# A change to a kernel

A Trainium2 kernel in Tile. Each change is traced through the code before it is run; then its result is given, and at the end why.

## The inputs

From the reference program:

~~~python
D_MODEL = 2048
BATCH = 1
SEQ = 512
DEPTH = 1
N_MIXERS = 4
PLE_DIM = 256
EPS = 1e-6
BLOCK = 128
SWA_HEADS = 32
SWA_KV_HEADS = 4
SWA_HEAD_DIM = 64
SWA_GROUP = SWA_HEADS // SWA_KV_HEADS
SWA_WIDTH = SWA_HEADS * SWA_HEAD_DIM
SWA_KV_WIDTH = SWA_KV_HEADS * SWA_HEAD_DIM
WINDOW = 128
REL_BUCKETS = 32
REL_MAX_DIST = 128
CONV_WIDTH = D_MODEL
CONV_TAPS = 3
SSM_WIDTH = D_MODEL
SSM_GROUP = 16
SSM_STATE = 64
SSM_GROUPS = SSM_WIDTH // SSM_GROUP
DT_MIN = 1e-3
DT_MAX = 1e-1
FOX_HEADS = 32
FOX_HEAD_DIM = 64
FOX_WIDTH = FOX_HEADS * FOX_HEAD_DIM
kernel_name = 'hybrid_swa_conv_s5_fox_trunk'
~~~

The reference program's inputs, by name, type and shape:

~~~text
x: float32 [1, 512, 2048]
p: float32 [1, 1, 512, 256]
norm_g: float32 [1, 2048]
final_g: float32 [2048]
rel_bias: float32 [32, 32]
swa_w_in: float32 [1, 2048, 4608]
swa_w_out: float32 [1, 2048, 2048]
swa_sinks: float32 [1, 32]
conv_w_in: float32 [0, 2048, 8192]
conv_kernel: float32 [0, 3, 2048]
conv_w_out: float32 [0, 2048, 2048]
ssm_w_in: float32 [0, 2048, 4096]
ssm_lam_re: float32 [0, 128, 64]
ssm_lam_im: float32 [0, 128, 64]
ssm_log_dt: float32 [0, 128]
ssm_b_re: float32 [0, 128, 64, 16]
ssm_b_im: float32 [0, 128, 64, 16]
ssm_c_re: float32 [0, 128, 16, 64]
ssm_c_im: float32 [0, 128, 16, 64]
ssm_d: float32 [0, 2048]
ssm_w_glu: float32 [0, 2048, 4096]
ssm_b_glu: float32 [0, 4096]
ssm_w_out: float32 [0, 2048, 2048]
fox_w_in: float32 [0, 2048, 8192]
fox_w_fg: float32 [0, 2048, 32]
fox_b_fg: float32 [0, 32]
fox_w_out: float32 [0, 2048, 2048]
ple_proj: float32 [1, 256, 2048]
ple_norm: float32 [1, 2048]
ple_gate: float32 [1, 2048, 2048]
~~~

## The kernel

This version passes the check below. Parts that the changes do not touch are left out, as marked.

~~~python
from contextlib import ExitStack
from functools import partial as partial_of
import numpy as np
import concourse.bass as bass
import concourse.tile as tile
from concourse import mybir
from concourse._compat import with_exitstack
F32 = mybir.dt.float32
F32R = mybir.dt.float32r
AF = mybir.ActivationFunctionType
ALU = mybir.AluOpType
AX = mybir.AxisListType
PSUM = bass.MemoryType.PSUM
D = 2048
S = 512
P = 128
KC = D // P
NB = S // P
HEADS = 32
KVH = 4
HD = 64
PAIRS = HEADS // 2
TWOS = PAIRS // 2
HB = P // 2
UNITS = S // HB
QB = P // 4
KEYS = P + QB
BUCKETS = 32
MAX_DIST = 128
WINDOW = 128
PLE = 256
EPS = 1e-6
MASKED = -3.0e38
TOEP = 384
WARM = 24
XW = S + 1 + 768
def bucket_of(dist):
    exact = BUCKETS // 2
    d = np.maximum(dist, 1).astype(np.float32)
    large = exact + (
        np.log(d / exact) / np.log(MAX_DIST / exact) * (BUCKETS - exact)
    ).astype(np.int32)
    large = np.minimum(large, BUCKETS - 1)
    return np.where(dist < exact, dist, large).astype(np.int32)
@with_exitstack
def trunk_kernel(ctx: ExitStack, tc: tile.TileContext, a: dict):
    nc = tc.nc
    def pool(name, bufs=1, **kw):
        return ctx.enter_context(tc.tile_pool(name=name, bufs=bufs, **kw))
# ... lines 50 to 53 left out
    others = {"s": banks_s.enter_context(tc.tile_pool(name="psum_s", bufs=2, space=PSUM))}
    pn = const.tile([P, KC], F32, name="pn")
# ... lines 56 to 59 left out
    more = mid.enter_context(tc.tile_pool(name="more", bufs=KC // 2))
    def quarter(name):
        return whole.tile([P, 4, S], F32, tag="quarter", name=name)
    def bank(name, tag):
        return others.get(tag, psum).tile([P, 512], F32, tag=tag, name=name)
    WE = 1024
    class Weights:
        def __init__(self, ahead):
            self.srcs, self.ahead, self.raw, self.made = [], ahead, [], []
            self.todo, self.asked, self.apart = [], 0, False
        def add(self, src):
            self.srcs.append(src)
        def load(self, upto):
            for i in range(len(self.raw), upto):
                self.raw.append(wpool.tile([P, WE], F32, tag="wraw", name=f"wraw{i}"))
                nc.sync.dma_start(self.raw[i], self.srcs[i])
        def _make(self, i):
            self.load(min(i + 2, len(self.srcs)))
            raw = self.raw[i]
            hi = wpool.tile([P, WE], F32R, tag="whi", name=f"whi{i}")
            lo = wpool.tile([P, WE], F32R, tag="wlo", name=f"wlo{i}")
            nc.scalar.copy(hi, raw)
            nc.vector.tensor_sub(lo, raw, hi.bitcast(F32))
            self.made.append(tuple(t.rearrange("p (k c) -> p k c", k=8) for t in (hi, lo)))
        def get(self, i):
            while self.asked <= min(i + self.ahead, len(self.srcs) - 1):
                self.todo.append(partial_of(self._make, self.asked))
                self.asked += 1
            while self.todo and not (self.apart and i < len(self.made)):
                self.todo.pop(0)()
            return self.made[i]
    W = Weights(ahead=2)
    def mm3(ps, sh, sl, mh, ml, first, last, more=False):
        nc.tensor.matmul(ps, sh, mh, start=first, stop=False, skip_group_check=more)
        nc.tensor.matmul(ps, sh, ml, start=False, stop=False, skip_group_check=more)
        nc.tensor.matmul(ps, sl, mh, start=False, stop=last, skip_group_check=more)
    sinkb = const.tile([P, TWOS], F32, name="sinkb")
    warm = const.tile([P, 1], F32, tag="one", name="warm")
# ... lines 98 to 113 left out
    rstd1 = const.tile([P, NB], F32, name="rstd1")
    ssq1 = const.tile([P, NB], F32, tag="sums", name="ssq1")
    def run(gen):
        for _ in gen:
            pass
    def rsqrt_mean(out, ssq, n, nm):
        w = out.shape[-1]
        of = nm if w == 1 else "r"
        ms, rt, y, t = (
            const.tile([P, 1 if w == 1 else NB], F32, tag=f"{v}_{of}", name=f"{v}_{nm}")[:, :w]
# ... lines 124 to 144 left out
    kvq = mid.enter_context(tc.tile_pool(name="kvq", bufs=1))
    rb = kvq.tile([P, S], F32, name="rb")
    pre = ExitStack()
    start_pool = pre.enter_context(tc.tile_pool(name="start", bufs=3))
    front = ExitStack()
    for k in range(KC):
# ... lines 151 to 156 left out
        both = start_pool.tile([P, 2 * 768], F32R, tag="w0s", name=f"w0s{k}")
        high_at, low_at = {512: 0, 0: 256, 256: 512}, {256: 768, 0: 1024, 512: 1280}
        def part_of(at, c, n=256):
            return both[:, at[c] : at[c] + n]
        def two_of(at):
            return both[:, min(at[0], at[256]) : max(at[0], at[256]) + 256].rearrange("p (n c) -> p n c", n=2)
        half = S // 2
        xw = start_pool.tile([P, XW], F32, tag="xw", name=f"xw{k}")
# ... lines 165 to 171 left out
        h = room.tile([P, S], F32R, tag="ah", name=f"xh{k}")
        l = room.tile([P, S], F32R, tag="al", name=f"xl{k}")
        h2, l2 = (v.rearrange("p (n c) -> p n c", n=2) for v in (h, l))
        def high(n=slice(0, 2)):
            nc.scalar.mul(h2[:, n], xr[:, n], g1)
        def low(n=slice(0, 2)):
            nc.vector.scalar_tensor_tensor(
                out=l2[:, n], in0=xr[:, n], scalar=g1, in1=h2[:, n].bitcast(F32), op0=ALU.mult, op1=ALU.subtract
            )
        def weights(c, n, cast):
            src = xw[:, w_at[c] : w_at[c] + n]
            to, rest = part_of(high_at, c, n), part_of(low_at, c) if n == 256 else two_of(low_at)[:, ::-1]
            cast(to, src)
            if n > 256:
                src, to = src.rearrange("p (n c) -> p n c", n=2), two_of(high_at)
            nc.vector.tensor_sub(rest, src, to.bitcast(F32))
        if k == 0:
            first, second = slice(0, 1), slice(1, 2)
# ... lines 190 to 251 left out
    Q = {}
    def evac_q(c, ps, to=None):
        to = ps if to is None else to
        d, u = divmod(c, 2)
        if u == 0:
            Q[d] = kvq.tile([P, S // QB, 4, QB], F32R, tag="q", name=f"q{d}", bufs=2)
        halves = slice(0, 64), slice(64, 128)
        def scaled():
            nc.vector.scalar_tensor_tensor(out=to, in0=ps, scalar=HD ** -0.5, in1=rb, op0=ALU.mult, op1=ALU.mult)
        def split(low):
            for e in range(2):
                src = to[halves[e]].rearrange("p (s q) -> p s q", q=QB)
                hi, lo = Q[d][halves[e], :, 2 * u + e], Q[d][halves[1 - e], :, 2 * u + e]
                if low:
                    nc.vector.tensor_sub(lo, src, hi.bitcast(F32))
                else:
                    nc.scalar.copy(hi, src)
# ... lines 269 to 279 left out
    both_kt = kvq.tile([P, 2, S], F32, name="kt")
    kt = [both_kt[:, t] for t in range(2)]
    K = {}
    def make_key(h):
        t, e = divmod(h, 2)
        k = K[h] = kvq.tile([P, S // QB, 2, QB], F32R, tag="k", name=f"k{h}", bufs=2)
        same = slice(64 * e, 64 * e + 64)
        def part(low):
            src = kt[t][same].rearrange("p (j k) -> p j k", k=QB)
            for o in (slice(0, 64), slice(64, 128)):
                if low:
                    nc.vector.tensor_sub(k[o, :, 1], src, k[same, :, 0].bitcast(F32))
                else:
                    nc.scalar.copy(k[o, :, 0], src)
        return partial_of(part, False), partial_of(part, True)
    heads = lambda v: v.rearrange("p (h d) -> p h d", h=KVH)
    V = [kvq.tile([P, KVH, 2, HD], F32R, name=f"V{t}") for t in range(NB)]
    def split(dst, v):
        return (
            lambda: nc.scalar.copy(dst[:, :, 0, :], heads(v)),
            lambda: nc.vector.tensor_sub(dst[:, :, 1, :], heads(v), dst[:, :, 0, :].bitcast(F32)),
        )
# ... lines 302 to 329 left out
    spsum = mid.enter_context(tc.tile_pool(name="psum_w", bufs=1, space=PSUM))
    operands = mid.enter_context(tc.tile_pool(name="operands", bufs=1, reuse_waits="tile"))
    apool = mid.enter_context(tc.tile_pool(name="attn", bufs=1, reuse_waits="tile"))
    U, T, PT, O, gates, biases = {}, {}, {}, {}, {}, {}
    DV = operands.tile([P, NB - 1, 2, KVH * 2 * HD], F32R, name="DV")
    twice = operands.tile([P, KVH * 2 * HD], F32R, name="twice")
    def spread_first():
        src = V[0][:HB].rearrange("p h l d -> p (h l d)").bitcast(F32)
        for o in range(2):
            nc.sync.dma_start(twice[HB * o : HB * o + HB].bitcast(F32), src)
    diffs = {}
    def make_diff(n):
        if n == 1:
            diffs["all"] = quarter("diffs").rearrange("p k t -> p (k t)")
        w = KVH * HD
        v = values[0] if n == 3 else diffs["all"][:, 3 * S + (n - 1) * w : 3 * S + n * w]
        lower, upper = slice(0, HB), slice(HB, P)
        nc.gpsimd.tensor_sub(v[lower], values[n][lower], values[n - 1][lower])
        nc.gpsimd.tensor_sub(v[upper], values[n - 1][upper], values[n][upper])
        dst = diffs["all"][:, (n - 1) * S : n * S].bitcast(F32R)
        diffs[n] = split(dst.rearrange("p (h l d) -> p h l d", h=KVH, l=2), v)
    def spread_diff(n):
        src = diffs["all"][:, (n - 1) * S : n * S]
        for b in range(2):
            for o in range(2):
                nc.sync.dma_start(DV[HB * o : HB * o + HB, n - 1, b].bitcast(F32), src[HB * b : HB * b + HB])
    def first_chores(i, step):
        if step == 0 and i < NB - 1:
            make_diff(i + 1)
        if step == 0 and i == 1:
            spread_first()
        if step and 1 <= i < NB:
            diffs[i][step - 1]()
        if step == 2 and 1 <= i - 1 < NB:
            spread_diff(i - 1)
        if step and 1 <= i - 2 < NB:
            split(V[i - 2], values[i - 2])[step - 1]()
    def load_bias(d):
        biases[d] = apool.tile([P, KEYS], F32, tag="bias", name=f"bias{d}", bufs=2)
        for h in range(4):
            src = bass.AP(
                tensor=tdram.tensor, offset=tdram.offset + (4 * d + h) * TOEP + P - QB, ap=[[1, QB], [1, KEYS]]
            )
            nc.sync.dma_start(biases[d][QB * h : QB * h + QB], src)
    def scores(i):
# ... lines 375 to 378 left out
        s_ps = spsum.tile([P, 2, S], F32, tag="w", name=f"s{i}")
# ... lines 380 to 384 left out
        W = KEYS + 2
        t = apool.tile([P, 2, W], F32, tag="t", name=f"t{i}", bufs=3)
        at = t[:, 0, 0:1]
        def two(of, stride, n):
            return bass.AP(tensor=at.tensor, offset=at.offset + of, ap=[at.ap[0], [stride, 2], [1, n]])
        def by_block(out, u, n):
            of = s_ps[:, u, : 2 * n].rearrange("p (j l k) -> p l j k", l=2, k=QB)
            return out.rearrange("p (j k) -> p j k", k=QB), of[:, 0], of[:, 1]
# ... lines 393 to 419 left out
        sm = apool.tile([P, 24], F32, tag="sm", name=f"sm{i}", bufs=4)
# ... lines 421 to 432 left out
        if not v:
            T[a] = operands.tile([P, 512], F32, tag="turned", name=f"turned{a}", bufs=2)
        to = T[a].rearrange("p (j v u q) -> p v u j q", j=4, v=2, u=2)[:, v]
        for u in range(2):
            out, src = to[:, u], pr[u].rearrange("p (j q) -> p j q", q=QB)
            if g == 0:
                out = to[:, 1, 2 * u : 2 * u + 2]
            if late and (g + u) % 2:
                out, src = (w.rearrange("p (x y) q -> p x y q", x=2) for w in (out, src))
# ... lines 442 to 444 left out
    def within(v, a):
        return v[:, :, QB if a % (UNITS // 2) == 0 else 0 :]
    def send(a):
        apart_of[a] = tc.dram_tile([P, 512], F32, name=f"turned_of{a}")
        nc.scalar.dma_start(*(within(v.rearrange("p (j x) -> p j x", j=4), a) for v in (apart_of[a], T.pop(a))))
    def fetch(a):
        back[a] = operands.tile([P, 512], F32, tag="back", name=f"back{a}", bufs=2)
        src = apart_of.pop(a).rearrange("(h k) (j x) -> j k h x", h=4, j=4)
        for j in range(4):
            to = back[a][QB * j : QB * j + QB].rearrange("p (h x) -> p h x", h=4)
            nc.sync.dma_start(within(to, a), within(src[j], a))
    def turn(i):
        g = i % UNITS
        a, v = divmod(i, 2)
        src = back[a].rearrange("p (h v x) -> p v h x", h=4, v=2)[:, v]
        r = operands.tile([P, 2, 256], F32R, tag="r", name=f"r{i}", bufs=2)
# ... lines 461 to 475 left out
        if g >= 2:
            own = operands.tile([P, 2, 256], F32R, tag="own", name=f"own{i}", bufs=2)
# ... lines 478 to 485 left out
        yield
        if own is not None:
            here, there = slice(HB, P), slice(0, HB)
            if g % 2 == 0:
                here, there = there, here
            nc.scalar.copy(own[there, 0], own[here, 1].bitcast(F32))
    def weigh(i):
# ... lines 493 to 496 left out
        if g == 0:
            U[d] = both_kt if d == 6 else apool.tile([P, 2, S], F32, tag="u", name=f"u{d}", bufs=2)
# ... lines 499 to 505 left out
        for low in range(2 if g else 0):
            nc.tensor.matmul(out, first, r[:, low], start=low == 0, stop=own is None and low == 1)
        if own is not None:
            nc.tensor.matmul(
                out, DV[:, n - 1, b, kv * 2 * HD : (kv + 1) * 2 * HD], own[:, 0], start=False, stop=True
            )
        yield
        if b:
            dst = U[d][:, :, n * P : (n + 1) * P].rearrange("p u (b q) -> p b u q", b=2)
            lower, upper = slice(0, 64), slice(64, 128)
            tmp = apool.tile([P, 2, 2, HB], F32, tag="tmp", name=f"tmp_{i}", bufs=1)
# ... lines 517 to 527 left out
    def gate_value(c):
        src = gates[c // 4][:, c % 4, :]
        nc.vector.scalar_tensor_tensor(
            out=src, in0=src, scalar=0.5, in1=U[c // 2][:, c % 2], op0=ALU.mult, op1=ALU.mult
        )
    def open_gate(c, ps):
        x = gates[c // 4][:, c % 4, :]
        def opened():
            nc.vector.scalar_tensor_tensor(out=x, in0=ps, scalar=1.0, in1=x, op0=ALU.add, op1=ALU.mult)
            open_gates.add(c)
            if c in weighed:
                idle.append(partial_of(gate_value, c))
        return (
            lambda: nc.vector.tensor_mul(x, ps, rb),
            lambda: nc.scalar.activation(ps, x, AF.Tanh, scale=0.5),
            opened,
        )
    def blk(t):
        return slice(t * P, (t + 1) * P)
    rooms = []
    ORDER_OUT, ORDER_PLE = (1, 7, 6, 5, 3, 2, 4), (1, 7, 2, 6, 5, 3, 4)
    summed, copies, adds = {}, [], []
    def block(nm, r, c, jj, m):
        r = r if nm == "w_out" else 3 - r
        return a[nm][2 * (c - 1) + jj, 4 * (r - 1) + m]
    SUMS = [("w_out", 7), ("w_out", 5), ("w_out", 6), ("w_out", 4), ("ple_gate", 7), ("ple_gate", 5)]
    BASE = {7: (1, 2), 5: (1, 1), 6: 7, 4: 6}
    MORE = {7: (2, 2), 5: (1, 2), 6: (1, 1), 4: (2, 1)}
    for nm, p in SUMS:
        for jj in range(2):
            for m in range(4):
                t = summed[nm, p, jj, m] = tc.dram_tile([P, WE], F32, name=f"{nm}_{p}_{jj}_{m}")
                copies.append((t, block(nm, *BASE[p], jj, m) if p in (7, 5) else summed[nm, BASE[p], jj, m]))
                adds.append((t, block(nm, *MORE[p], jj, m)))
    for m in range(4):
        summed["ple_gate", 6, 1, m] = tc.dram_tile([P, WE], F32, name=f"ple_gate_6_1_{m}")
    SUM_STEPS = 2 * len(copies) + 6
    SUMS_EARLY = 16
    def sum_weights(i):
        if i % 2 == 0 and i // 2 < len(copies):
            nc.sync.dma_start(*copies[i // 2])
        elif i % 2 == 1 and 0 <= i // 2 - 3 < len(adds):
            nc.gpsimd.dma_start(*adds[i // 2 - 3], accum_op=ALU.add, max_dma_last_dim=8192)
    class Pieces:
        def __init__(self):
            self.specs, self.base, self.made, self.grown, self.due = [], {}, {}, {}, []
        def add(self, kind, srcs, key=None):
            self.specs.append((kind, srcs, key))
        def _prepare(self, i):
# ... lines 577 to 583 left out
            else:
                if kind == "seed":
                    t = self.grown[key] = rooms[0].tile([P, WE], F32, tag="grown", name=f"grown{i}", bufs=8)
                else:
                    self.raws += 1
                    if far_from <= i < far_to:
                        t = rooms[0].tile([P, WE], F32, tag="grown", name=f"braw{i}", bufs=8)
                    elif rooms and i >= far_to and self.raws % 4 == 0:
                        t = rooms[0].tile([P, WE], F32, tag="fourth", name=f"braw{i}")
                    else:
                        t = wpool.tile([P, WE], F32, tag="wraw", name=f"braw{i}")
                nc.sync.dma_start(t, src)
            self.base[i] = t
        def _split(self, i):
            raw = self.base.pop(i)
            hi = wpool.tile([P, WE], F32R, tag="whi", name=f"bhi{i}")
            lo = wpool.tile([P, WE], F32R, tag="wlo", name=f"blo{i}")
            n = raw.shape[-1]
            nc.scalar.copy(hi[:, :n], raw)
            nc.vector.tensor_sub(lo[:, :n], raw, hi[:, :n].bitcast(F32))
            self.made[i] = tuple([t[:, :512], t[:, 512:]] for t in (hi, lo))
        def split_last(self, k, hi, lo):
            i = len(self.specs) - 8 + k
            raw = self.base.pop(i)
            nc.scalar.copy(hi, raw)
            nc.vector.tensor_sub(lo, raw, hi.bitcast(F32))
            self.made[i] = tuple([t[:, :512], t[:, 512:]] for t in (hi, lo))
        done = raws = 0
        def ahead(self, i):
            last = len(self.specs) - 9
            for n in range(max(i, 0), min(i + 6, last) + 1):
                kind = self.specs[n][0]
                if n not in self.base and n >= self.done and kind not in ("grow", "again", "emb") and (kind == "seed" or n <= i + (5 if far_from <= n < far_to else 4 if i >= far_to else 3)):
                    self._prepare(n)
            first = at_ple[ORDER_PLE[0], 0][0] - 4
            if first <= i < first + 4 and seeds[i - first] not in self.base:
                self._prepare(seeds[i - first])
            while self.done <= min(i + 2, last):
                self._split(self.done)
                self.done += 1
        def get(self, i):
            self.ahead(i)
            key = self.specs[i][2]
            if key is not None:
                n = next((n for n in range(i + 1, len(self.specs)) if self.specs[n][2] == key), None)
                if n is not None:
                    self.due.append((i + (2 if self.specs[i][0] == "seed" else 3), n))
                    self.due.sort()
            while self.due and self.due[0][0] <= i:
                self._prepare(self.due.pop(0)[1])
            return self.made.pop(i)
    B = Pieces()
    def add_stage(nm, order):
        at = {}
        for p in order:
            for jj in range(2):
                at[p, jj] = []
                for m in range(4):
                    at[p, jj].append(len(B.specs))
                    if (nm, p, jj, m) in summed:
                        src = summed[nm, p, jj, m]
                    else:
                        src = block(nm, *{1: (1, 1), 2: (2, 1), 3: (2, 2), 6: (1, 1), 4: (2, 1)}[p], jj, m)
                    growing = () if nm == "w_out" else (7, 6, 4)
                    kind = "one" if p not in growing else "seed" if p == growing[0] else "grow"
                    if kind == "grow" and (nm, p, jj, m) in summed:
                        kind = "again"
                    B.add(kind, src, (nm, jj, m) if p in growing else None)
                    if nm == "w_out" and (p, jj, m) in EMBED_AT:
                        at.setdefault("embed", []).append(len(B.specs))
                        B.add("emb", None)
        return at
    EMBEDS = {
        (6, 1): [(1, 1)], (5, 0): [(5, 0)], (5, 1): [(5, 1)], (3, 0): [(3, 0)], (3, 1): [(3, 1)],
    }
    EMBED_AT = [
# ... lines 660 to 665 left out
    class Forms:
        def __init__(self, quarters, nm):
            self.q, self.nm, self.made = quarters, nm, {}
        def steps(self, p):
            self.made[p] = []
            for h in range(2):
                a11, a21, a12, a22 = (
                    self.q[v][:, :, c : c + 256] if v in self.q else None for v in (h, 2 + h) for c in (0, 256)
                )
                src, sub = {
                    1: (a11, None), 7: (a11, (a21, a11)), 6: (a11, (a22, a11)),
                    5: (a21, (a21, a22)), 3: (a11, (a12, a11)), 4: (a22, None), 2: (a12, None),
                }[p]
                if sub:
                    nc.vector.tensor_sub(src, *sub)
                    yield
                for n in range(2):
                    v = src[:, 2 * n : 2 * n + 2]
                    fh = acts.tile([P, 2, 256], F32R, tag="ah", name=f"fh{self.nm}{p}_{h}{n}")
                    fl = acts.tile([P, 2, 256], F32R, tag="al", name=f"fl{self.nm}{p}_{h}{n}")
                    if p == 1:
                        nc.scalar.mul(fh, v, -1.0)
                        nc.vector.scalar_tensor_tensor(
                            out=fl, in0=v, scalar=-1.0, in1=fh.bitcast(F32), op0=ALU.mult, op1=ALU.subtract
                        )
                    else:
                        nc.scalar.copy(fh, v)
                        nc.vector.tensor_sub(fl, v, fh.bitcast(F32))
                    self.made[p].append((fh, fl))
                    yield
    out_forms = Forms(gates, "o")
    first_form = out_forms.steps(1)
    def projections():
        parts = {}
        for m, (kind, c) in enumerate(kinds):
            while any(v in chores for v in parts.get(m - 2, ())):
                chores.pop(0)()
            ps = bank(f"{kind}ps{c}", "p")
            for k in range(KC):
                if m == len(kinds) - 1 and k % 8 == 0:
                    B.ahead(k // 8 - 2)
                if m == len(kinds) - 1 and 2 <= k:
                    next(first_form, None)
                wh, wl = W.get(2 * m + k // 8)
                mm3(ps, wh[:, k % 8, :], wl[:, k % 8, :], xh[k], xl[k], k == 0, k == KC - 1)
                if k == KC - 1:
                    if kind == "g" and c % 4 == 0:
                        gates[c // 4] = quarter(f"gate{c // 4}")
                    parts[m] = (evac_q if kind == "q" else open_gate)(c, ps)
                    chores.extend(parts[m])
                yield
    proj = projections()
    load_bias(0)
    W.apart = True
    for n in range(KC):
        next(proj)
        if n % 4 == 3 and W.todo:
            W.todo.pop(0)()
    blocks = TWOS * UNITS
    def sums_in(i):
        if i == 0:
            return range(0, SUMS_EARLY, 2)
        if i < 4:
            return range(4 * i + 3, min(4 * i + 7, SUMS_EARLY), 2)
        n, of = SUM_STEPS - SUMS_EARLY, blocks
        return range(SUMS_EARLY + (i - 4) * n // of, SUMS_EARLY + (i - 3) * n // of)
    left = KC * (len(kinds) - 1)
    def some(of, n=1):
        for _ in range(min(n, len(of))):
            of.pop(0)()
    softmax = iter(())
    total = left
    turned = iter(())
    for i in range(blocks + 7):
        before, softmax = softmax, scores(i) if i < blocks else iter(())
        value = weigh(i - 7) if 7 <= i else iter(())
        next(value, None)
        next(softmax, None)
        next(turned, None)
        next(before, None)
        next(softmax, None)
        first_chores(i, 0)
        if i in (6, 20, 36):
            idle.extend(make_key(1 + i // 16))
        share = total * (i + 1) // (blocks + 6) - total * i // (blocks + 6) if i < blocks + 6 else 0
        left -= share
        for n in range(max(share, 6)):
            if n < share:
                next(proj)
            if n == 4 and i % 2 == 0 and 2 <= i <= blocks:
                send(i // 2 - 1)
            if n == 2 and i % 2 == 0 and 4 <= i <= blocks + 2:
                fetch(i // 2 - 2)
            if n == 2:
                next(turned, None)
            if n == 1:
                next(before, None)
            if n == 2:
                next(value, None)
            if n == 0:
                some(W.todo)
            if n in (0, 4):
                first_chores(i, 1 + n // 4)
                some(chores or idle)
            if n == 2 and len(chores) > 1:
                some(chores)
            if n == 3:
                next(softmax, None)
            if n == 5:
                next(softmax, None)
            if n == 2:
                turned = turn(i - 5) if 5 <= i < blocks + 5 else iter(())
                next(turned, None)
        if i < blocks + 4:
            for n in sums_in(i):
                sum_weights(n)
    for _ in proj:
        pass
    while chores or idle:
        some(chores or idle)
    during.close()
    mid.close()
    others["s"] = pool("psum_s2", space=PSUM, bufs=2, reuse_waits="tile")
    late = pool("late", reuse_waits="tile")
    rooms.append(late)
    x1s = late.tile([P, 4, NB, 512], F32, name="x1s")
    x1 = [x1s[:, j] for j in range(4)]
    ssq2 = const.tile([P, NB, 4], F32, name="ssq2")
    ssq3 = const.tile([P, NB, 5], F32, name="ssq3")
    chain = {}
    def banks(p, jj, nm):
        if p in (6, 5, 3):
            return chain[jj]
        tag = "sp"[jj] if p not in (7, 2) else "to"[jj] if nm == "o" else "o" if p == 2 else "t"
        ps = [bank(f"{nm}{p}_{jj}_{tb}", tag) for tb in range(2)]
        if p == 1:
            chain[jj] = ps
        return ps
    later = []
    def some_later(parts):
        for _ in range(-(-len(later) // parts)):
            later.pop(0)()
    def unit(p, jj, at, forms, todo, between=lambda m, ps: None):
        ps = banks(p, jj, forms.nm)
        f = forms.made[p]
        first = p not in (6, 5, 3)
        for m in range(4):
            bh, bl = B.get(at[p, jj][m])
            for kk in range(2):
                k = 2 * m + kk
                fh, fl = f[m]
                for tb in range(2):
                    mm3(ps[tb], fh[:, kk, blk(tb)], fl[:, kk, blk(tb)], bh[kk], bl[kk], first and k == 0, k == 7, not first)
            some_later(4 - m)
            todo()
            between(m, ps)
        return ps
    def load_x(j, queue):
        queue.dma_start(x1[j], a["x"].rearrange("(t p) d -> p t d", p=P)[:, :, j * 512 : (j + 1) * 512])
    def partial(nm):
        return late.tile([P, 2, 2, 512], F32, tag="partial", name=nm, bufs=3)
    s1, s2, s7 = partial("s1"), partial("s2"), partial("s7")
    squares_due = []
    root_due = None
    soon = {}
    ROOT_AT = (6, 0, 2), (6, 1, 0)
    def squares(t, j):
        nc.scalar.activation(s2[:, 1, t % 2], x1[j][:, t, :], AF.Square, accum_out=ssq2[:, t, j : j + 1])
    hT, swapped = {}, {}
    SQ = P // 4
    apart, gathered = {}, {}
    def turn_blocks(j, th):
        room = {(2, 1): s2, (0, 1): s1}.get((j, th))
        if room is not None:
            t = room[:, 0].rearrange("p n c -> p (n c)")
        else:
            t = late.tile([P, WE], F32, tag="e", name=f"blocks{j}_{th}", bufs=2)
        to = t.rearrange("p (a k t q) -> p t k a q", a=4, k=4, t=2)
        for tb in range(2):
            assert not missing[j, 2 * th + tb]
            src = x1[j][:, 2 * th + tb, :].rearrange("p (k a q) -> p k a q", k=4, a=4)
            nc.vector.transpose(to[:, tb], src)
        apart[j, th] = tc.dram_tile([P, WE], F32, name=f"apart{j}_{th}")
        nc.gpsimd.dma_start(apart[j, th], t)
    def gather_blocks(j, th):
        src = apart[j, th].rearrange("(b i) (a x) -> a i b x", b=4, a=4)
        room = s1[:, j % 2] if not th else s7[:, 0 if j == 1 else j % 2] if j != 0 else s2[:, 0]
        to = gathered[j, th] = room.rearrange("p n c -> p (n c)")
        for quad in range(4):
            nc.gpsimd.dma_start(to[SQ * quad : SQ * quad + SQ].rearrange("p (b x) -> p b x", b=4), src[quad])
    def scale_turned(j, th):
        if j not in hT:
            hT[j] = swapped[(j + 2) % 4] = quarter(f"hT{j}")
        src = gathered[j, th].rearrange("p (b k t q) -> p k b t q", b=4, k=4, t=2)
        for n in range(4):
            to = hT[j][:, n, th * 256 : th * 256 + 256].rearrange("p (t b q) -> p b t q", t=2, b=4)
            nc.scalar.mul(to, src[:, n], pn[:, 4 * j + n : 4 * j + n + 1])
    turns_at = {
        (2, 0, 0): [(turn_blocks, 2, 0)], (2, 0, 1): [(turn_blocks, 3, 0)],
        (2, 0, 2): [(gather_blocks, 2, 0), (turn_blocks, 2, 1)], (2, 0, 3): [(gather_blocks, 3, 0), (turn_blocks, 3, 1)],
        (2, 1, 0): [(gather_blocks, 2, 1)], (2, 1, 1): [(scale_turned, 2, 0), (gather_blocks, 3, 1)],
        (2, 1, 2): [(scale_turned, 3, 0)],
        (4, 0, 0): [(turn_blocks, 0, 0), (scale_turned, 2, 1)], (4, 0, 1): [(scale_turned, 3, 1)],
        (4, 0, 2): [(gather_blocks, 0, 0), (turn_blocks, 1, 0)], (4, 1, 0): [(gather_blocks, 1, 0)],
        (1, 0, 0): [(scale_turned, 0, 0), (turn_blocks, 0, 1)],
        (1, 0, 1): [(gather_blocks, 0, 1), (turn_blocks, 1, 1)],
        (1, 0, 2): [(gather_blocks, 1, 1), (scale_turned, 1, 0)],
        (1, 1, 2): [(scale_turned, 0, 1)], (7, 0, 1): [(scale_turned, 1, 1)],
    }
    def turns_due(at):
        for part, j, th in turns_at.get(at, ()):
            part(j, th)
    ple_forms = Forms(swapped, "g")
    ple_first = ple_forms.steps(1)
    missing = {(j, t): {(0, 0): 2, (1, 0): 3, (0, 1): 1, (1, 1): 2}[t // 2, j // 2] for j in range(4) for t in range(NB)}
    def add_to_x(j, t, sign, ps):
        xt = x1[j][:, t, :]
        if sign > 0:
            nc.vector.tensor_add(xt, ps, xt)
        else:
            nc.vector.tensor_sub(xt, xt, ps)
        missing[j, t] -= 1
        if not missing[j, t]:
            if j >= 2 and t >= 2:
                squares(t, j)
            else:
                squares_due.append(partial_of(squares, t, j))
    embeds = {
        (c, jj): tc.dram_tile([P, 2, 512], F32, name=f"embeds{c}_{jj}") for c in (1, 5, 3, 4) for jj in range(2)
    }
    class Embedding:
        def __init__(self, at):
            self.at, self.done = at, 0
            flat = lambda v: v.rearrange("p a b c -> p (a b c)")
            v1, v7 = flat(s1), flat(s7)
            self.b1, self.b4, self.b5 = v7[:, :512], v7[:, 512:WE], v7[:, WE:]
            self.b2, self.b3 = v1[:, :WE], v1[:, WE:]
            self.p = s2[:, 0]
            self.forms, self.X, self.temp = {}, {}, {}
            self.next = 0
        def src(self, r, c, jj):
            return a["ple_proj"][(r - 1) * P : r * P, (2 * (c - 1) + jj) * 512 : (2 * (c - 1) + jj + 1) * 512]
        def left(self):
            self.left_of = late.tile([P, 2, 512], F32, tag="spare", name="left_of")
        def prepare(self, step):
            b1, b4, b5 = self.b1, self.b4, self.b5
            (b20, b21), (b30, b31) = ((v[:, :512], v[:, 512:]) for v in (self.b2, self.b3))
            b50, b51 = b5[:, :512], b5[:, 512:]
            load = nc.sync.dma_start
            add = partial_of(nc.gpsimd.dma_start, accum_op=ALU.add)
            src = self.src
            if step == "p":
                load(self.p, a["pT"])
            elif step == "forms":
                self.make_forms()
            elif step == "load0":
                load(b4, src(1, 2, 0))
                load(b31, src(2, 2, 0))
                load(b1, src(1, 1, 0))
                load(b20, src(2, 1, 0))
            elif step == "sums0":
                load(b50, src(2, 1, 0))
                load(b51, src(1, 1, 1))
                nc.vector.tensor_add(b30, b4, b31)
                nc.vector.tensor_add(b21, b30, b1)
                add(b4, src(1, 1, 0))
                add(b50, b21)
                B.base.update(zip(self.at, (b1, self.b2, self.b3, b4, b5)))
            elif step == "load1":
                load(b1, src(1, 2, 1))
            elif step == "load2":
                load(b20, src(2, 1, 1))
            elif step == "load3":
                load(b31, src(2, 2, 1))
            elif step == "sums1":
                load(b4, src(2, 1, 1))
                nc.vector.tensor_add(b30, b1, b31)
                nc.vector.tensor_add(b21, b30, b51)
                add(b1, src(1, 1, 1))
                add(b4, b21)
                B.base.update(zip(self.at[5:], (self.b2, self.b3, b1, b4)))
        def make_forms(self):
            r = self.p
            high, low = (late.tile([P, WE], F32R, tag="e", name=f"p_{v}", bufs=2) for v in ("high", "low"))
            rest = late.tile([P, D], F32R, tag="fg", name="p_rest")
            (a11, a21), (a12, a22) = ((r[:, k, :256], r[:, k, 256:]) for k in range(2))
            at = {
                1: (rest[:, WE : WE + 256], rest[:, WE + 256 : WE + 512]),
                24: (high[:, :512], low[:, :512]), 75: (high[:, 512:], low[:, 512:]), 63: (rest[:, :512], rest[:, 512:WE]),
            }
            self.forms[1] = at[1]
            for q in (24, 75, 63):
                for n in range(2):
                    self.forms[q // 10 if n == 0 else q % 10] = tuple(v[:, n * 256 : n * 256 + 256] for v in at[q])
            def split(q, v):
                fh, fl = at[q]
                nc.scalar.copy(fh, v)
                nc.vector.tensor_sub(fl, v, fh.bitcast(F32))
            fh, fl = at[1]
            nc.scalar.mul(fh, a11, -1.0)
            nc.vector.scalar_tensor_tensor(
                out=fl, in0=a11, scalar=-1.0, in1=fh.bitcast(F32), op0=ALU.mult, op1=ALU.subtract
            )
            split(24, r[:, 1])
            nc.vector.tensor_sub(a11, a21, a11)
            nc.vector.tensor_sub(a21, a21, a22)
            split(75, r[:, 0])
            nc.vector.tensor_sub(a11, a22, a11)
            nc.vector.tensor_sub(a21, a12, a11)
            split(63, r[:, 0])
        def times(self, q, piece, half, banks, first=False):
            fh, fl = self.forms[q]
            (bh, bl) = (v[half] for v in piece)
            for tb in range(2):
                mm3(banks[tb], fh[:, blk(tb)], fl[:, blk(tb)], bh, bl, first, True, True)
        def bank_pair(self, name, tag):
            return [bank(f"{name}{self.done}_{tb}", tag) for tb in range(2)]
        def room(self, c):
            return late.tile([P, 2, 512], F32, tag="grown", name=f"made{c}_{self.done}", bufs=8)
        def keep(self, c, jj, fill, to=None):
            to = self.room(c) if to is None else to
            for tb in range(2):
                fill(to[:, tb], tb)
            nc.gpsimd.dma_start(embeds[c, jj], to)
        def slot(self):
            k = self.done
            jj = 0 if k < 5 else 1
            piece = B.get(self.at[k])
            if k == 0:
                self.left()
            if k in (4, 8):
                self.times(4, piece, 0, self.Z)
                self.keep(4, jj if k == 8 else 0, lambda to, tb: nc.scalar.copy(to, self.Z[tb]))
            if k in (0, 4):
                self.X = self.bank_pair("eX", "t")
# ... lines 1001 to 1004 left out
            elif k in (1, 5):
                self.times(2, piece, 0, self.O)
                self.times(6, piece, 1, self.X)
                self.keep(1, jj, lambda to, tb: nc.scalar.copy(to, self.O[tb]))
                self.Y = self.bank_pair("eY", "o")
                for tb in range(2):
# ... lines 1011 to 1019 left out
            elif k in (3, 7):
                self.W = self.bank_pair("eW", "o")
                self.times(5, piece, 0, self.W, True)
                self.keep(5, jj, lambda to, tb: nc.vector.tensor_add(to, self.W[tb], self.left_of[:, tb]))
                self.keep(3, jj, lambda to, tb: nc.vector.tensor_add(to, self.W[tb], to), self.upper)
                self.Z = self.bank_pair("eZ", "o")
                for tb in range(2):
# ... lines 1027 to 1033 left out
    def add_y(p, jj, tb, ps):
        c11, c12, c21, c22 = ((2 * v + jj, 2 * u + tb) for u in range(2) for v in range(2))
        whither = {
            1: [(c11, -1)], 2: [(c11, 1)], 7: [(c22, 1), (c21, -1)], 6: [(c21, -1)], 5: [(c22, 1)], 3: [(c12, 1)],
            4: [(c21, 1)],
        }[p]
        for (j, t), sign in whither:
            add_to_x(j, t, sign, ps)
# ... lines 1042 to 1049 left out
    for n, p in enumerate(ORDER_OUT):
# ... lines 1051 to 1057 left out
        for jj in range(2):
            later.extend(held.pop(waiting.get((p, jj)), ()))
            calls = iter(range(4))
            def between(m, ps):
                if (p, jj, m) in EMBED_AT:
                    embedding.slot()
            def todo():
                step = next(calls)
                part = x_at.get((p, jj, step))
                if part is not None:
                    load_x(part, nc.sync)
                if (p, jj, step) in sum_copies:
# ... lines 1070 to 1076 left out
                part = embed_steps.get((p, jj, step))
                if part is not None:
                    embedding.prepare(part)
                next(nxt, None)
# ... lines 1081 to 1097 left out
    power = const.tile([P, NB], F32, name="power")
    nc.gpsimd.memset(power, -0.5)
    def power_of_mean(out, ssq, nm):
        w = out.shape[-1]
        ms = const.tile([P, NB], F32, tag="ms_r", name=f"ms_{nm}")[:, :w]
        nc.vector.tensor_scalar(ms, ssq, 1.0 / D, EPS, op0=ALU.mult, op1=ALU.add)
        yield
        nc.gpsimd.tensor_tensor(out, ms, power[:, :w], op=ALU.pow)
    rstd2 = const.tile([P, NB], F32, name="rstd2")
    ss2 = const.tile([P, NB], F32, tag="sums", name="ss2")
    done = {t: 0 for t in range(NB)}
    embed_of = {}
    def load_embeds(c, jj):
        t = embed_of[c, jj] = late.tile([P, 2, 512], F32, tag="e", name=f"e{c}_{jj}", bufs=2)
        nc.sync.dma_start(t, embeds[c, jj])
    def embeds_for(of, which):
        return {t: embed_of[of, which][:, t % 2] for t in ((2, 3) if of == 5 else (0, 1))}
    embed_loads = {
        (6, 0, 3): (1, 0), (6, 1, 1): (1, 1), (5, 0, 1): (5, 0), (5, 1, 1): (5, 1), (3, 0, 1): (3, 0), (3, 1, 1): (3, 1),
        (3, 1, 3): (4, 0),
    }
    def gated(t, j, zin, z, e, c=slice(0, 512), share=1.0):
        n = done[t]
        done[t] += 1
        xt = x1[j][:, t, c]
        nc.scalar.activation(z, zin, AF.Sigmoid, scale=rstd2[:, t : t + 1])
        yield
        nc.vector.tensor_mul(z, e[:, c], z)
        if (t >= 2) == (j >= 2) or (t, j) in ((0, 2), (1, 2), (2, 0)):
            if t < 2 and j < 2:
                yield
            nc.gpsimd.dma_start(xt, z, accum_op=ALU.add)
        else:
            nc.vector.tensor_add(xt, xt, z)
        yield
        if (t, j) == (3, 1) and share != 1.0:
            flat = x1s.rearrange("p j t c -> p (j t c)")
            at = (NB + 3) * 512
            xt = flat[:, at + c.start : at + c.stop + 1]
            nc.vector.scalar_tensor_tensor(
                out=s2[:, 1, 1, c.start - 1 : c.stop], in0=xt, scalar=share, in1=xt, op0=ALU.mult, op1=ALU.mult,
                accum_out=ssq3[:, t, n : n + 1],
            )
        else:
            nc.scalar.activation(z, xt, AF.Square, accum_out=ssq3[:, t, n : n + 1])
    def gain(j):
        return fg[:, j * 512 : (j + 1) * 512]
    def by_gain(t, j):
        nc.vector.tensor_mul(x1[j][:, t, :], x1[j][:, t, :], gain(j))
    def store(t, j):
        nc.sync.dma_start(a["out"][t * P : (t + 1) * P, j * 512 : (j + 1) * 512], x1[j][:, t, :])
    def row(t, j, yn):
        xt = x1[j][:, t, :]
        nc.vector.scalar_tensor_tensor(out=xt, in0=xt, scalar=yn, in1=gain(j), op0=ALU.mult, op1=ALU.mult)
    def gate(p, jj, ps, e):
        zs = []
        for tb in range(2):
            v1, v2, v7 = s1[:, jj, tb], s2[:, jj, tb], s7[:, jj, tb]
            if p == 1:
                nc.scalar.mul(v1, ps[tb], -1.0)
            elif p == 7:
                (nc.vector.tensor_copy if tb else nc.scalar.copy)(v7, ps[tb])
            elif p == 2:
                nc.vector.tensor_add(v1, ps[tb], v1)
            elif p == 6:
                nc.vector.tensor_add(v2, ps[tb], v7)
            elif p == 5:
                nc.vector.tensor_add(v7, ps[tb], v7)
                zs.append((2 + tb, 2 + jj, v7, v7))
            elif p == 3:
                zs.append((tb, 2 + jj, ps[tb], v1))
            else:
                zs.append((tb, jj, v1, v1))
        return [gated(*z, e[z[0]]) for z in zs]
    def gate_later(*v):
        zs = gate(*v)
        steps = [[partial_of(next, z, None) for z in zs] for _ in range(4 if v[0] == "sum" else 3)]
        if v[0] in (5, 3, "sum"):
            moved.append(steps.pop())
        if v[0] == "sum":
            moves.extend(steps.pop())
        if v[:2] == (5, 0):
            steps.insert(0, [lambda: None])
        later[:0] = [step for of in steps for step in of]
    moved, moves = [], []
    rooms4 = {}
    early = {(3, 0, 0): 0, (3, 0, 2): 1, (3, 0, 3): 2, (3, 1, 0): 3, (3, 1, 1): 4, (3, 1, 2): 5, (3, 1, 3): 6}
    lower, upper = slice(0, 288), slice(288, 512)
    opened = {}
    def open_bank(jj, tb, tag, c=slice(0, 512)):
        ps = opened[jj, tb, c.start] = bank(f"open{jj}_{tb}_{c.start}", tag)
        nc.scalar.mul(ps[:, c], s2[:, jj, tb, c], -1.0)
    opens = {
        (3, 1, 0): (0, 0, "t"), (3, 1, 1): (1, 0, "t"), (3, 1, 2): (0, 1, "o"), (3, 1, 3): (1, 1, "o", lower),
    }
    def split_last(k):
        if k % 2 == 0:
            rooms4[k // 2] = quarter(f"last{k}").rearrange("p k t -> p (k t)").bitcast(F32R)
        tag = {"tag": "grown", "bufs": 8} if k else {"tag": "spare"}
        lo = late.tile([P, WE], F32R, name=f"low{k}", **tag)
        B.split_last(k, rooms4[k // 2][:, k % 2 * WE : (k % 2 + 1) * WE], lo)
    for n, p in enumerate(ORDER_PLE[:-1]):
        if n == 1:
            last_out.close()
            ctx.enter_context(
                tc.manual_schedule(
                    engines={getattr(mybir.EngineType, v) for v in ("PE", "SP", "DVE", "Activation", "Pool")}
                )
            )
        nxt = soon.pop(ORDER_PLE[n + 1]) if ORDER_PLE[n + 1] in soon else ple_forms.steps(ORDER_PLE[n + 1])
        for jj in range(2):
            calls = iter(range(4))
            def todo():
                nonlocal root_due, fg
                step = next(calls)
                k = early.get((p, jj, step))
                if (p, jj, step) in embed_loads:
                    load_embeds(*embed_loads[p, jj, step])
                if (p, jj, step) == (5, 0, 2):
                    assert len(moves) == 4
                    while moves:
                        moves.pop(0)()
                if (p, jj, step) == (5, 0, 3):
                    for square in moved.pop(0):
                        square()
                if (p, jj, step) == (3, 1, 0):
                    fg = late.tile([P, D], F32, tag="fg", name="fg")
                    nc.sync.dma_start(fg, a["final_g"].partition_broadcast(P))
                if p in (1, 7):
                    turns_due((p, jj, step))
                if (p, jj) == (1, 0):
                    return
                if (p, jj, step) != (7, 0, 0):
                    next(nxt, None)
                if p == 1:
                    next(nxt, None)
                if (p, jj, step) == ROOT_AT[0]:
                    assert not squares_due
                    nc.vector.tensor_reduce(ss2, ssq2, axis=AX.X, op=ALU.add)
                    root_due = power_of_mean(rstd2, ss2, "r2")
                    next(root_due)
                if (p, jj, step) == ROOT_AT[1]:
                    run(root_due)
                if (p, jj, step) == (1, 1, 3):
                    soon[6] = ple_forms.steps(6)
                    next(soon[6])
                if squares_due and (p == 1 and step in (0, 3) or (p, jj) in ((7, 1), (6, 0))):
                    squares_due.pop(0)()
                if (p, jj, step) == (7, 1, 1):
                    nc.scalar.activation(ss2[:, :1], power[:, :1], AF.Sigmoid)
                if k is not None:
                    split_last(k)
                if (p, jj, step) in opens:
                    open_bank(*opens[p, jj, step])
            def between(m, ps):
                if (p, m) == (7, 3):
                    gate(p, jj, ps, None)
                if (p, jj, m) == (6, 1, 1):
                    later.append(partial_of(gate_later, "sum", 0, None, embeds_for(1, 0)))
            ps = unit(p, jj, at_ple, ple_forms, todo, between)
            last_two, held_e = (p, jj) == (3, 1), {}
            if not (p == 7 or last_two):
                later.insert(0, partial_of(gate_later, p, jj, ps, held_e))
            for of, which in EMBEDS.get((p, jj), ()):
                e = embeds_for(of, which)
                held_e.update(e)
                if of == 1:
                    later.insert(1, partial_of(gate_later, "sum", which, None, dict(e)))
                    held_e.clear()
            if p == 5:
                while moved:
                    later.extend(moved.pop(0))
        run(nxt)
    while later:
        later.pop(0)()
    f = ple_forms.made[4]
    def block(jj, tb, c=slice(0, 512), share=1.0):
        ps = opened[jj, tb, c.start]
        for k in range(8):
            fh, fl = f[k // 2]
            bh, bl = B.made[at_ple[4, jj][k // 2]]
            mm3(
                ps[:, c], fh[:, k % 2, blk(tb)], fl[:, k % 2, blk(tb)], bh[k % 2][:, c], bl[k % 2][:, c],
                False, k == 7, True,
            )
        return gated(2 + tb, jj, ps[:, c], s2[:, jj, tb, c], embed_of[4, jj][:, tb], c, share)
    split_last(7)
    open_bank(1, 1, "s", upper)
    two = gate(3, 1, ps, e)
    for _ in range(2):
        for g in two:
            next(g)
    load_embeds(4, 1)
    for step in moved.pop(0):
        step()
    yn2 = const.tile([P, 3], F32, name="yn2")
    ssum = const.tile([P, 3], F32, name="ssum")
    nc.gpsimd.memset(power[:, 3:], 0.5)
    def rows_by_gain(t):
        for j in (2, 3):
            row(t, j, yn2[:, t : t + 1])
            store(t, j)
    def rows_by_root(t, js):
        for j in js:
            nc.scalar.mul(x1[j][:, t, :], x1[j][:, t, :], yn2[:, t : t + 1])
            store(t, j)
    run(two[0])
    by_gain(0, 0)
    first = block(0, 0)
    next(first)
    next(first)
    run(two[1])
    for step in moved.pop(0):
        step()
    assert not moved
    for t, j in ((1, 0), (0, 1), (1, 1)):
        by_gain(t, j)
    nc.vector.tensor_reduce(ssum[:, :2], ssq3[:, :2, :4], axis=AX.X, op=ALU.add)
    root = power_of_mean(yn2[:, :2], ssum[:, :2], "r3")
    next(root)
    run(root)
    for j in (2, 3):
        by_gain(2, j)
    g = block(1, 0)
    next(g)
    rows_by_gain(0)
    next(g)
    rows_by_root(0, range(2))
    rows_by_gain(1)
    run(first)
    run(g)
    rows_by_root(1, range(2))
    nc.vector.tensor_reduce(ssum[:, 2:], ssq3[:, 2, :4], axis=AX.X, op=ALU.add)
    root = power_of_mean(yn2[:, 2:], ssum[:, 2:], "r4")
    next(root)
    run(root)
    for j in (2, 3):
        by_gain(3, j)
    for j in range(2):
        row(2, j, yn2[:, 2:])
        store(2, j)
    g = block(0, 1)
    next(g)
    next(g)
    rows_by_root(2, (2, 3))
    run(g)
    base, yn = (const.tile([P, 1], F32, name=f"{v}_3") for v in ("base", "yn"))
    g = block(1, 1, lower)
    next(g)
    next(g)
    by_gain(3, 0)
    run(g)
    n = done[3]
    last = block(1, 1, upper, 1.0 / D)
    next(last)
    nc.vector.tensor_reduce(base, ssq3[:, 3, :n], axis=AX.X, op=ALU.add)
    nc.vector.tensor_scalar_add(base, base, EPS * D)
    nc.gpsimd.tensor_tensor(x1[2][:, 0, 0:1], base, power[:, 3:], op=ALU.pow)
    nc.vector.tensor_mul(x1[1][:, 3, lower], x1[1][:, 3, lower], gain(1)[:, lower])
    n += 1
    next(last)
    run(last)
    nc.gpsimd.tensor_tensor(yn, ssq3[:, 3, n - 1 : n], power[:, :1], op=ALU.pow)
    def scaled(x):
        nc.vector.tensor_scalar_mul(x, x, yn)
    xs = [x1[j][:, 3, :] for j in range(4)]
    def scaled_by_gain(x, c):
        nc.vector.scalar_tensor_tensor(out=x, in0=x, scalar=yn, in1=gain(1)[:, c], op0=ALU.mult, op1=ALU.mult)
    scaled(xs[0])
# ... lines 1367 to 1407 left out
def kernel(**inputs):
# ... lines 1409 to 1412 left out
    for name, v in laid_out(inputs).items():
        arrays[f"in_{name}"] = v
        aps[name] = nc.dram_tensor(f"in_{name}", v.shape, mybir.dt.from_np(v.dtype), kind="ExternalInput").ap()
    aps["out"] = nc.dram_tensor("out_0", (S, D), F32, kind="ExternalOutput").ap()
# ... lines 1417 to 1421 left out
~~~

## The check

Each version is built for the chip and then run in the instruction-level simulator with its race detector on. The run must end, and the outputs must be finite and agree with the reference within bounds. A version can fail by a data race, a semaphore race, a deadlock, NaN or inf, wrong values, a read of memory that it has not written, or a refusal by the build. The simulator fills memory that was never written with NaN and refuses most reads of bytes that still belong to an earlier tile. Tile gives a tile its slot at its first write; tiles of one tag take their slots in the order in which the code first writes them, while other ready work may be reordered; a deadlock over slots is found when the kernel is built.

## Change 1, to the kernel above

~~~diff
--- before.py
+++ after.py
@@ -796,7 +796,7 @@
     def banks(p, jj, nm):
         if p in (6, 5, 3):
             return chain[jj]
-        tag = "sp"[jj] if p not in (7, 2) else "to"[jj] if nm == "o" else "o" if p == 2 else "t"
+        tag = "sp"[jj] if p not in (7, 2) else "to"[jj] if nm == "o" else "ot"[jj] if p == 2 else "t"
         ps = [bank(f"{nm}{p}_{jj}_{tb}", tag) for tb in range(2)]
         if p == 1:
             chain[jj] = ps
@@ -870,7 +870,7 @@
         (1, 0, 0): [(scale_turned, 0, 0), (turn_blocks, 0, 1)],
         (1, 0, 1): [(gather_blocks, 0, 1), (turn_blocks, 1, 1)],
         (1, 0, 2): [(gather_blocks, 1, 1), (scale_turned, 1, 0)],
-        (1, 1, 2): [(scale_turned, 0, 1)], (7, 0, 1): [(scale_turned, 1, 1)],
+        (7, 0, 1): [(scale_turned, 0, 1)], (7, 0, 2): [(scale_turned, 1, 1)],
     }
     def turns_due(at):
         for part, j, th in turns_at.get(at, ()):
@@ -1238,7 +1238,7 @@
                     next(root_due)
                 if (p, jj, step) == ROOT_AT[1]:
                     run(root_due)
-                if (p, jj, step) == (1, 1, 3):
+                if (p, jj, step) == (7, 1, 0):
                     soon[6] = ple_forms.steps(6)
                     next(soon[6])
                 if squares_due and (p == 1 and step in (0, 3) or (p, jj) in ((7, 1), (6, 0))):
~~~

### Trace

1. The diff in order.
   - Hunk 1: in the second stage, `banks` gives product 2 tag "ot"[jj], so jj=0 keeps "o" and jj=1 takes "t". Shape and bank count are unchanged.
   - Hunk 2: `scale_turned(0,1)` moves from (1,1,2) to (7,0,1), and `scale_turned(1,1)` from (7,0,1) to (7,0,2). It touches hT0, hT1, s2[:,0] and s7[:,0].
   - Hunk 3: creating `soon[6]` and its first `next` move from (1,1,3) to (7,1,0). It touches the quarters behind a11 and a22.

2. Hunk 1, predecessors in "t". `ORDER_PLE` is (1,7,2,6,5,3,4). Product 7 uses "t" for both jj. Does anything still hold those banks at (2,1)? `if (p, m) == (7, 3): gate(p, jj, ps, None)` copies both tb banks into s7 inside the unit, on ScalarE for tb=0 and VectorE for tb=1. So both "t" readers of product 7 are emitted before product 2 begins, and for its bank the first matmul of (2,1) waits on them.

3. Hunk 1, successors. (2,1) is read by `nc.vector.tensor_add(v1, ps[tb], v1)`, put in `later` after that unit and emitted during (6,0). The next "t" users are `open_bank` at (3,1,0) and (3,1,1), far later. For "o", the (2,0) reader is emitted in (2,1), and the next users are the opens at (3,1,2) and (3,1,3). No reader stands behind the writer that needs its bank, so no slot cycle arises.

4. Accumulation flags. Product 2 has `first` true, so k=0 starts with `start=True`. The Trainium skill's PSUM page says such a matmul clears the bits over its bank's zero region. Each tb has a whole 512-column bank, so stale bits from product 7 are cleared and no other open group shares it. The chain banks lie in "s" and "p". `tensor_add` has one PSUM input, which stays legal.

5. Hunk 2, source of `scale_turned(0,1)`. `gather_blocks(0,1)` at (1,0,1) puts it in `s2[:, 0]`. Could that be overwritten before (7,0,1)? `squares` writes `s2[:, 1, ...]`. The gate of product 1 writes s1, that of product 7 writes s7. The first new write to s2[:,0] is the gate of product 6 with jj=0. The printed lines leave the bytes alone until read.

6. Source of `scale_turned(1,1)`. Its room is `s7[:, 0 if j == 1 ...]`, so s7[:,0]. The gate of (7,0) writes v7 = s7[:,0,tb] at m=3. In `unit`, `todo()` runs before `between(m, ps)` each trip; the read at m=2 is therefore a full trip ahead of the write at m=3. On the VectorE copy Tile places the wait for the ScalarE reads. The margin shrank by one trip, but the order holds.

7. Does `turns_due` fire there? `if p in (1, 7): turns_due((p, jj, step))` stands ahead of the early return, so keys (7,0,1) and (7,0,2) both run once.

8. Readers of the moved destinations. hT0 is swapped[2] and hT1 is swapped[3]. In `steps`, the four views are a11, a21 from q[h] and a12, a22 from q[2+h]; th=1 fills columns 256 to 512, so it is a22. Product 7 reads a11 and a21; product 2 reads a12. During product 7 only `steps(2)` advances, at (7,0,1) to (7,1,0), reading columns 0 to 256, filled at (1,0,0) and (1,0,2). No a22 reader comes before the moved writes.

9. Hunk 3. The first `next(soon[6])` emits `tensor_sub(a11, a22, a11)` for h=0. a22 was written at (7,0,1), ahead of (7,1,0). a11 must already have been split for product 7: `steps(7)` needs six yields, and (1,1) calls `next` twice in each of four steps, so it is finished before product 7. Its h=1 part needs hT1, which is filled at (7,0,2) and read during product 2.

10. Is `soon[6]` found? At n=1 the next product is 2, not in `soon`. At n=2, `ORDER_PLE[3]` is 6 and `soon.pop(6)` finds the generator made at (7,1,0). The sub is applied exactly once.

11. The moves now fall inside `tc.manual_schedule`. Can fixed engine order deadlock? The ScalarE scales wait on gathers issued at (1,0,1) and (1,0,2); those wait on `turn_blocks` stores of the same stage. The VectorE sub at (7,1,0) waits on ScalarE work from (7,0,1). All waits point backward. What `last_out` holds is unprinted; s2, s7 and the quarters come from `late` and `whole`.

12. Weighing: no fault was found in any hunk. The riskiest access is the late read of s7[:,0] at (7,0,2), closed by `todo()` preceding `between(m, ps)` and the m=3 gate. Forecast: the version passes.

Verdict before the run: it passes the check (chance of passing: 93 in 100).

### Result

The version passed the check.

## Why change 1 passed

A near version read memory that it had not written, or went out of bounds:

~~~text
RuntimeError: Attempt to read data for sbuf tensor hT0_6649 (id: 935) accessed memory that's potentially conflicting with
  - gate2_4169 (line 62, id: 534)
~~~

From that version to this one:

~~~diff
--- before.py
+++ after.py
@@ -1239,5 +1239,5 @@
                 if (p, jj, step) == ROOT_AT[1]:
                     run(root_due)
-                if (p, jj, step) == (1, 1, 3):
+                if (p, jj, step) == (7, 1, 0):
                     soon[6] = ple_forms.steps(6)
                     next(soon[6])
~~~

The place most exposed is the first `next(soon[6])`. In `Forms.steps(6)` it emits `nc.vector.tensor_sub(src, *sub)` with sub `(a22, a11)`. For h=0, a22 is `self.q[2]`, columns 256 to 512, and `swapped[(j + 2) % 4] = quarter(f"hT{j}")` makes that hT0. Those columns come only from `(scale_turned, 0, 1)`, now at (7,0,1). The new condition `(p, jj, step) == (7, 1, 0)` puts the read three `todo` calls later, so the write precedes it in program order and Tile orders the pair.

The near version differs in that condition alone: it kept `(1, 1, 3)`, two calls before (7,0,1). At that point only `(scale_turned, 0, 0)` had filled hT0's columns 0 to 256. The other half of the quarter slot still belonged to gate2, which is what the message says: hT0 read while "potentially conflicting with" gate2. The message names the tiles, not the instruction; the reader is likely that `tensor_sub`. The rule, that most reads of bytes still owned by an earlier tile are refused, comes from the stated check and the message. What a chip would compute from those bytes was not run.

The trace in hindsight. The forecast was right, and step 9 decided it: a22 "was written at (7,0,1), ahead of (7,1,0)". Step 8 is false in "During product 7 only `steps(2)` advances": `steps(6)` also advances once, at (7,1,0), and reads a22; step 9 has it right. Step 11's "The moves now fall inside" is true of where all three land, but `scale_turned(1,1)` already ran inside at (7,0,1), so only `scale_turned(0,1)` and the `soon[6]` start cross over. The recounts hold: six yields against eight `next` calls in (1,1), four yields for `steps(2)`. Step 2's waits on "t" and step 11 rest partly on unprinted lines (the bank count of "t", `last_out`). The pass settles the slot and deadlock doubts for the build and simulator only.

To carry over. When a change delays the writer of part of a tile in a hand-placed step table, resolve every view (here a22 through `swapped`) to its tile and columns, and check that each reader's step, including generators started early such as `soon[6]`, comes after the new writing step.
